# A change to a kernel

A Trainium2 kernel in Tile for eight cores. Each change is traced through the code before it is run; then its result is given, and at the end why.

## The inputs

From the reference program:

~~~python
D_MODEL = 1024
BATCH = 1
SEQ = 512
DEPTH = 2
D_FF = 2816
N_EVEN = (DEPTH + 1) // 2
N_ODD = DEPTH // 2
S5_WIDTH = D_MODEL // 2
S5_GROUP = 16
S5_GROUPS = S5_WIDTH // S5_GROUP
S5_STATE = 64
GLA_HEADS = 4
GLA_DK = D_MODEL // 4 // GLA_HEADS
GLA_DV = D_MODEL // 2 // GLA_HEADS
GLA_RANK = 16
GLA_GATE_NORM = 16.0
RET_HEADS = 8
RET_DK = D_MODEL // RET_HEADS
RET_DV = 2 * D_MODEL // RET_HEADS
ROPE_BASE = 10000.0
CHUNK = 64
EPS = 1e-6
AB_IN = S5_WIDTH + 2 * GLA_HEADS * GLA_DK + 2 * GLA_HEADS * GLA_DV + 2 * GLA_RANK
AB_OUT = S5_WIDTH + GLA_HEADS * GLA_DV
RET_IN = 2 * RET_HEADS * RET_DK + 2 * RET_HEADS * RET_DV
RET_OUT = RET_HEADS * RET_DV
kernel_name = 'hybrid_s5_gla_retention_macaron_encoder'
_first_inputs = setup_float32
_narrow_inputs = setup_float32
~~~

The reference program's inputs, by name, type and shape, before any split over the cores:

~~~text
x: bfloat16 [1, 512, 1024]
ffn1_norm: bfloat16 [2, 1024]
ffn1_w1: bfloat16 [2, 1024, 5632]
ffn1_w2: bfloat16 [2, 2816, 1024]
mix_norm: bfloat16 [2, 1024]
ffn2_norm: bfloat16 [2, 1024]
ffn2_w1: bfloat16 [2, 1024, 5632]
ffn2_w2: bfloat16 [2, 2816, 1024]
ab_w_in: bfloat16 [1, 1024, 2080]
s5_lambda_re: bfloat16 [1, 2, 32, 64]
s5_lambda_im: bfloat16 [1, 2, 32, 64]
s5_b_re: bfloat16 [1, 2, 32, 64, 16]
s5_b_im: bfloat16 [1, 2, 32, 64, 16]
s5_c_re: bfloat16 [1, 2, 32, 16, 64]
s5_c_im: bfloat16 [1, 2, 32, 16, 64]
s5_log_dt: bfloat16 [1, 2, 32]
s5_d: bfloat16 [1, 512]
s5_w_glu: bfloat16 [1, 512, 512]
gla_w_gk: bfloat16 [1, 2, 16, 256]
gla_b_gk: bfloat16 [1, 2, 256]
gla_norm: bfloat16 [1, 512]
ab_w_out: bfloat16 [1, 1024, 1024]
ret_w_in: bfloat16 [1, 1024, 6144]
ret_norm: bfloat16 [1, 2048]
ret_w_out: bfloat16 [1, 2048, 1024]
final_norm: bfloat16 [1024]
~~~

## The kernel

This version passes the check below. Parts that the changes do not touch are left out, as marked.

~~~python
import math
import numpy as np
import ml_dtypes
from concourse import mybir
import concourse.bass as bass
BF = mybir.dt.bfloat16
F32 = mybir.dt.float32
I32 = mybir.dt.int32
ACT = mybir.ActivationFunctionType
OP = mybir.AluOpType
GROUPS = [list(range(8))]
EPS = 1e-6
MAGIC = 12582912.0
TWO_PI = 6.283185
DFF = 352
_dbg = None
def input_shard_spec():
    return {}
def _tables():
    bf = lambda a: np.ascontiguousarray(a.astype(ml_dtypes.bfloat16))
    f32 = lambda a: np.ascontiguousarray(a.astype(np.float32))
    t = {}
    t["ident"] = bf(np.eye(128))
    zin = np.zeros((64, 4, 240))
    for g in range(4):
        for p in range(16):
            zin[16 * g + p, g, 112 + p] = 1
    t["zin"] = bf(zin.reshape(64, 960))
    zout = np.zeros((128, 8, 112))
    for s in range(8):
        for p in range(16):
            zout[16 * s + p, s, 48 + p] = 1
    t["zout"] = bf(zout.reshape(128, 896))
    j = np.arange(128)[:, None]
# ... lines 35 to 40 left out
    kk = np.tile(np.concatenate([np.arange(9), 8 * np.arange(64)])[None], (128, 1))
# ... lines 42 to 57 left out
def kernel(tc, ins, outs):
    nc = tc.nc
    pid = nc.partition_id()
    V, S, T = nc.vector, nc.scalar, nc.tensor
    tabs = {k: nc.inline_tensor(v, name="tab_" + k) for k, v in _tables().items()}
    out = outs[0]
    with tc.sbuf_pool(name="cst", bufs=1) as cst, tc.sbuf_pool(name="wk", bufs=2) as wk, \
            tc.sbuf_pool(name="one", bufs=1) as one, \
            tc.psum_pool(name="pmm", bufs=5) as pmm, tc.psum_pool(name="psm", bufs=3) as psm:
        def P(shape, dt=F32):
            return pmm.tile(shape, dt, name="mm")
        def Q(shape, dt=F32):
            return psm.tile(shape, dt, name="sm")
        def ld(dst, src, eng=None):
            (eng or nc.sync).dma_start(out=dst, in_=src)
        xin = cst.tile([64, 1024], BF, name="xin")
        for hf in range(2):
            ld(xin[hf * 32:(hf + 1) * 32, :], ins["x"][0, bass.ds(pid * 32 + hf * 256, 32), :])
        ident = cst.tile([128, 128], BF, name="ident")
        ld(ident[:], tabs["ident"][:, :], nc.scalar)
        grow = cst.tile([56, 128], BF, name="grow")
        for n, (nm, off) in enumerate((("ffn1_norm", 0), ("mix_norm", 16), ("ffn2_norm", 32))):
            ld(grow[off:off + 16, :], ins[nm][:, :].rearrange("l (c p) -> (l c) p", p=128), nc.scalar)
        ld(grow[48:56, :], ins["final_norm"][:].rearrange("(c p) -> c p", p=128), nc.scalar)
        def load_ffn(i, w1, w2, l):
            a = cst.tile([128, 8, 704], BF, name="w1_%d" % i, tag="w1", bufs=2)
            b = cst.tile([128, 3, 1024], BF, name="w2_%d" % i, tag="w2", bufs=2)
            for h in range(2):
                ld(a[:, :, h * DFF:(h + 1) * DFF],
                   w1[l, :, bass.ds(pid * DFF + h * 2816, DFF)].rearrange("(k p) f -> p k f", p=128))
            ld(b[:, 0:2, :], w2[l, bass.ds(pid * DFF, 256), :].rearrange("(k p) f -> p k f", p=128))
            ld(b[0:96, 2, :], w2[l, bass.ds(pid * DFF + 256, 96), :])
            return a, b
        ffw = [load_ffn(0, ins["ffn1_w1"], ins["ffn1_w2"], 0)]
        lam = []
        for nm in ("s5_lambda_re", "s5_lambda_im"):
            r = cst.tile([128, 2, 2], BF, name=nm)
            for d in range(2):
                ld(r[:, d], ins[nm][0, d, bass.ds(pid * 4, 4), :].rearrange("(gp q) n -> (q n) gp", q=2), nc.scalar)
            lam.append(r)
        ldt = cst.tile([128, 2, 2], BF, name="ldt")
        for q in range(2):
            for d in range(2):
                ld(ldt[q * 64:(q + 1) * 64, d],
                   ins["s5_log_dt"][0, d, bass.ds(pid * 4, 4)].rearrange("(gp q) -> q gp", q=2)[q].partition_broadcast(64),
                   nc.scalar)
        bmat = []
        for nm in ("s5_b_re", "s5_b_im"):
            r = cst.tile([128, 2, 2, 16], BF, name=nm)
            for d in range(2):
                ld(r[:, d], ins[nm][0, d, bass.ds(pid * 4, 4), :, :].rearrange("(gp q) n p -> (q n) gp p", q=2), nc.scalar)
            bmat.append(r)
        cmat = []
        for nm in ("s5_c_re", "s5_c_im"):
            r = cst.tile([16, 2, 4, 64], BF, name=nm)
            for d in range(2):
                ld(r[:, d], ins[nm][0, d, bass.ds(pid * 4, 4), :, :].rearrange("g p n -> p g n"), nc.scalar)
            cmat.append(r)
        dsk = cst.tile([16, 4], BF, name="dsk")
        ld(dsk[:], ins["s5_d"][0, bass.ds(pid * 64, 64)].rearrange("(g p) -> p g", p=16), nc.scalar)
        def const(nm, shape, dt):
            r = cst.tile(shape, dt, name="c_" + nm)
            ld(r[:], tabs[nm][:, :].rearrange("p (a b) -> p a b", a=shape[1]) if len(shape) == 3 else tabs[nm][:, :])
            return r
        kk = const("kk", [128, 73], F32)
        zin = const("zin", [64, 4, 240], BF)
        zout = const("zout", [128, 8, 112], BF)
        masks = const("masks", [128, 2, 128], BF)
        scan0 = const("scan0", [128, 512], F32)
        h0 = pid // 2
        win = ins["ab_w_in"]
        wa = cst.tile([128, 8, 544], BF, name="wa")
        def wa_ld(c0, n, off):
            ld(wa[:, :, c0:c0 + n], win[0, :, bass.ds(off, n)].rearrange("(k p) f -> p k f", p=128))
        for rep in range(2):
            wa_ld(rep * 64, 64, h0 * 64 + 512)
            wa_ld(128 + rep * 64, 64, h0 * 64 + 768)
        wa_ld(256, 64, pid * 64)
        wa_ld(320, 32, 2048)
        wa_ld(352, 64, pid * 64 + 1024)
        wa_ld(416, 64, h0 * 256 - pid * 64 + 1088)
        wa_ld(480, 64, pid * 64 + 1536)
        wgk = cst.tile([128, 128], BF, name="wgk")
        nc.gpsimd.memset(wgk[:], 0.0)
        bgk = cst.tile([128, 1], BF, name="bgk")
        for d in range(2):
            ld(wgk[64 + 16 * d:80 + 16 * d, d * 64:(d + 1) * 64], ins["gla_w_gk"][0, d, :, bass.ds(h0 * 64, 64)], nc.scalar)
            ld(bgk[d * 64:(d + 1) * 64, :], ins["gla_b_gk"][0, d, bass.ds(h0 * 64, 64)].unsqueeze(1), nc.scalar)
        gnr = cst.tile([64, 1], BF, name="gnr")
        ld(gnr[:], ins["gla_norm"][0, bass.ds(pid * 64, 64)].unsqueeze(1), nc.scalar)
        wglu = cst.tile([128, 8, 512], BF, name="wglu", tag="bigB")
        ld(wglu[64:128], ins["s5_w_glu"][0].rearrange("(r p) f -> p r f", p=64))
        wab = cst.tile([128, 8, 1024], BF, name="wab", tag="bigA")
        ld(wab[0:64], ins["ab_w_out"][0, 512:1024, :].rearrange("(r p) f -> p r f", p=64))
        ld(wab[64:128], ins["ab_w_out"][0, 0:512, :].rearrange("(r p) f -> p r f", p=64))
        ffw.append(load_ffn(1, ins["ffn2_w1"], ins["ffn2_w2"], 0))
        ffw.append(load_ffn(2, ins["ffn1_w1"], ins["ffn1_w2"], 1))
        wr = cst.tile([128, 8, 768], BF, name="wr", tag="bigA")
        for c0, n, off in ((0, 128, pid * 128), (128, 128, pid * 128 + 1024), (256, 256, pid * 256 + 2048),
                           (512, 256, pid * 256 + 4096)):
            ld(wr[:, :, c0:c0 + n], ins["ret_w_in"][0, :, bass.ds(off, n)].rearrange("(k p) f -> p k f", p=128))
        cosT = const("cos", [128, 512], F32)
        sinT = const("sin", [128, 512], F32)
        dec = cst.tile([128, 4, 512], BF, name="dec")
        ld(dec[:], tabs["decay"][bass.ds(pid * 128, 128), :].rearrange("p (a b) -> p a b", a=4))
        wro = cst.tile([128, 2, 1024], BF, name="wro", tag="bigB")
        ld(wro[:], ins["ret_w_out"][0, bass.ds(pid * 256, 256), :].rearrange("(k p) f -> p k f", p=128))
        rnr = cst.tile([128, 2], BF, name="rnr")
        ld(rnr[:], ins["ret_norm"][0, bass.ds(pid * 256, 256)].rearrange("(k p) -> p k", p=128), nc.scalar)
        ffw.append(load_ffn(3, ins["ffn2_w1"], ins["ffn2_w2"], 1))
        ones = cst.tile([128, 128], BF, name="ones")
        V.memset(ones[:], 1.0 / 1024)
        xT = cst.tile([128, 2, 8, 32], F32, name="xT")
# ... lines 171 to 173 left out
        for hf in range(2):
# ... lines 175 to 177 left out
        gain = cst.tile([128, 56], F32, name="gain")
        V.tensor_copy(gain[:], gps[:])
        def rsqrt(src, n, scale, tag):
            m = wk.tile([128, n], F32, name="rq_m" + tag)
            y = wk.tile([128, n], F32, name="rq_y" + tag)
            t = wk.tile([128, n], F32, name="rq_t" + tag)
            V.tensor_scalar(m[:], src, scale, EPS, OP.mult, OP.add)
            V.tensor_scalar(y[:].bitcast(I32), m[:].bitcast(I32), 1, None, OP.logical_shift_right)
            V.tensor_scalar(y[:].bitcast(I32), y[:].bitcast(I32), -1.0, 1597463007.0, OP.mult, OP.add)
            for a, b in ((-0.5, 1.5), (-0.5, 1.5), (-0.5, 1.5)):
                V.tensor_tensor(t[:], y[:], y[:], OP.mult)
                V.scalar_tensor_tensor(t[:], t[:], a, m[:], OP.mult, OP.mult)
                V.scalar_tensor_tensor(y[:], t[:], b, y[:], OP.add, OP.mult)
            return y
        def norm(hf, gi):
            sq = wk.tile([128, 256], BF, name="sq")
            xv = xT[:, hf].rearrange("p c t -> p (c t)")
            S.activation(sq[:], xv, ACT.Square)
            ms = Q([128, 32])
            for c in range(8):
                T.matmul(ms[:], ones[:], sq[:, c * 32:(c + 1) * 32], start=c == 0, stop=c == 7)
            xg = wk.tile([128, 8, 32], F32, name="xg")
            V.tensor_tensor(xg[:], xT[:, hf], gain[:, gi * 8:gi * 8 + 8].unsqueeze(2).to_broadcast([128, 8, 32]), OP.mult)
            r = rsqrt(ms[:], 32, 1.0, "n")
            h = wk.tile([128, 8, 32], BF, name="hn%d" % hf, bufs=1)
            V.tensor_tensor(h[:], xg[:], r[:].unsqueeze(1).to_broadcast([128, 8, 32]), OP.mult)
            return h
        def bcast(dst, src, **kw):
            with tc.collective(replica_groups=GROUPS, shared_outs=[dst], sems=1) as cc:
                (r,) = cc.sems
                inc = cc.remote_dma_broadcast_einops(dst, src, remote_sem=r, **kw)
                cc.wait_inc(r, inc, acquire=[dst])
        def gather(hf, gi):
            h = norm(hf, gi)
            ev = wk.tile([128, 8, 8, 32], BF, name="ev%d" % hf, bufs=1)
            bcast(ev[:], h[:], repeat="R p c t -> S p c R t")
            return ev
        def scatter(hf, part, scale):
            ss = wk.tile([128, 256], BF, name="ss%d" % hf, bufs=1)
            with tc.collective(replica_groups=GROUPS, shared_outs=[ss[:]], shared_ins=[part[:]], sems=1) as cc:
                (r,) = cc.sems
                inc = cc.remote_dma_broadcast_einops(ss[:], part[:], remote_sem=r, reduce="R p S f -> S p f", op=OP.add)
                cc.wait_inc(r, inc, acquire=[ss[:]], acquire_for_writing=[part[:]])
            xv = xT[:, hf].rearrange("p c t -> p (c t)")
            V.scalar_tensor_tensor(xv, ss[:], scale, xv, OP.mult, OP.add)
        def project_out(hf, w, kts, rhs, scale):
            part = wk.tile([128, 8, 8, 32], BF, name="part%d" % hf, bufs=1)
            for mp in range(4):
                ps = P([128, 2, 256])
                for u in range(2):
                    m = mp * 2 + u
                    for kt, kn in enumerate(kts):
                        T.matmul(ps[:, u, :], w[0:kn, kt, m * 128:(m + 1) * 128], rhs[0:kn, kt, :],
                                 start=kt == 0, stop=kt == len(kts) - 1)
                dst = part[:, :, mp * 2:mp * 2 + 2, :].rearrange("p s m t -> p m s t")
                src = ps[:].rearrange("p m (s t) -> p m s t", s=8)
                for u in range(2):
                    if (mp + u) % 2:
                        S.activation(dst[:, u], src[:, u], ACT.Copy)
                    else:
                        V.tensor_copy(dst[:, u], src[:, u])
            scatter(hf, part[:].rearrange("p s m t -> p s (m t)"), scale)
        def ffn(hf, ev, w):
            w1, w2 = w
            hid = wk.tile([128, 3, 256], BF, name="hid%d" % hf, bufs=1)
            for mt, mn in enumerate((128, 128, 96)):
                ps = P([128, 2, 256])
                for u in range(2):
                    for c in range(8):
                        T.matmul(ps[0:mn, u, :], w1[:, c, u * DFF + mt * 128:u * DFF + mt * 128 + mn],
                                 ev[:, c, :, :], start=c == 0, stop=c == 7)
                sg = wk.tile([128, 256], F32, name="sg")
                S.activation(sg[0:mn], ps[0:mn, 0, :], ACT.Silu)
                V.tensor_tensor(hid[0:mn, mt, :], sg[0:mn], ps[0:mn, 1, :], OP.mult)
            project_out(hf, w2, (128, 128, 96), hid, 0.5)
        def ffn_block(evs, i):
            for hf in range(2):
                ffn(hf, evs[hf], ffw[i])
        def s5_prepare():
            pt = {}
            f = lambda nm, shape, dt=F32: one.tile(shape, dt, name="s5_" + nm)
            dt_ = f("dt", [128, 4])
            fl = lambda t: t[:].rearrange("p a b -> p (a b)")
            S.activation(dt_[:], fl(ldt), ACT.Exp)
            lr = f("lr", [128, 4])
            V.tensor_scalar(lr[:], fl(lam[0]), -1e-4, None, OP.min)
            li = f("li", [128, 4])
            V.tensor_copy(li[:], fl(lam[1]))
            zr = f("zr", [128, 4])
            V.tensor_tensor(zr[:], lr[:], dt_[:], OP.mult)
            zi = f("zi", [128, 4])
            V.tensor_tensor(zi[:], li[:], dt_[:], OP.mult)
            def frac(dst, src, n):
                rr = one.tile(list(src.shape), F32, name="s5_fr%d" % n, tag="s5_fr%d" % min(n, 1))
                V.tensor_scalar(rr[:], src, MAGIC, MAGIC, OP.add, OP.subtract)
                V.tensor_tensor(dst, src, rr[:], OP.subtract)
            u0 = f("u0", [128, 4])
            V.tensor_scalar(u0[:], zi[:], 1.0 / (2 * math.pi), None, OP.mult)
# ... lines 276 to 334 left out
            wv = one.tile([128, 4, 2, 8, 16], BF, name="s5_wv", tag="s5_wv")
# ... lines 336 to 349 left out
            WV = f("WV", [128, 4, 2, 128], BF)
# ... lines 351 to 363 left out
            CA = f("CA", [128, 4, 2, 9, 16], BF)
# ... lines 365 to 410 left out
            TG = f("TG", [128, 4, 128], BF)
# ... lines 412 to 416 left out
            SN = f("SN", [128, 2, 4, 64])
# ... lines 418 to 429 left out
        def s5_core(pt, us, snd):
            up = P([128, 4, 64])
            for g in range(4):
                for s in range(8):
                    T.matmul(up[:, g, :], zin[:, g, 112 - 16 * s:240 - 16 * s],
                             us[:].rearrange("p (c s) -> p s c", s=8)[:, s, :], start=s == 0, stop=s == 7)
            U = one.tile([128, 4, 64], BF, name="U")
            S.activation(U[:], up[:], ACT.Copy)
            vp = P([128, 2, 4, 64])
            for dg in range(4):
                d, gp = divmod(dg, 2)
                for q in range(2):
                    for g2 in range(2):
                        g = gp * 2 + g2
                        rhs = U[:, g, :] if d == 0 else U[:, g, ::-1]
                        T.matmul(vp[g2 * 64:g2 * 64 + 64, q, dg, :], pt["WV"][:, dg, q, g2 * 64:g2 * 64 + 64], rhs,
                                 start=True, stop=True)
            f = lambda nm, shape, dt=F32: one.tile(shape, dt, name="s5c_" + nm)
            a = one.tile([128, 2, 4, 64], F32, name="s5c_a", tag="s5_wv")
            b = f("b", [128, 2, 4, 64])
            cb = pt["C"].unsqueeze(1).to_broadcast([128, 2, 4, 64])
            for q in range(2):
                V.tensor_tensor(a[:, q], vp[:, q], pt["C"], OP.mult)
                V.tensor_tensor(b[:, q], vp[:, 1 - q], pt["SN"][:, q], OP.mult)
            V.tensor_tensor(a[:], a[:], b[:], OP.add)
            z = f("z", [128, 2, 4, 64])
            fl = lambda t: t[:].rearrange("p a b c -> p (a b c)")
            V.tensor_tensor_scan(fl(z), fl(pt["rho"]), fl(a), 0.0, OP.mult, OP.add)
            for q in range(2):
                V.tensor_tensor(a[:, q], z[:, q], pt["C"], OP.mult)
                V.tensor_tensor(b[:, q], z[:, 1 - q], pt["SN"][:, q], OP.mult)
            xs = pt["xs"]
            for q in range(2):
                V.tensor_tensor(xs[:, q, :, 1:65], a[:, q], b[:, q], OP.subtract)
            yps = []
            Y = one.tile([128, 4, 64], BF, name="Y")
            for g2 in range(2):
                rows = slice(g2 * 64, g2 * 64 + 64)
                yp = P([128, 2, 64])
                for gp in range(2):
                    g = gp * 2 + g2
                    T.matmul(yp[:, gp, :], pt["TG"][:, g, :], U[:, g, :], start=True, stop=False)
                    for d in range(2):
                        dg = d * 2 + gp
                        k0 = 1 if d == 0 else 0
                        for q in range(2):
                            rhs = xs[rows, q, dg, 0:64] if d == 0 else xs[rows, q, dg, 63::-1]
                            T.matmul(yp[:, gp, :], pt["CA"][rows, dg, q, k0:k0 + 8, :].rearrange("p k q -> p (k q)"), rhs,
                                     start=False, stop=d == 1 and q == 1)
                V.tensor_copy(Y[:].rearrange("p (gp g2) c -> p g2 gp c", g2=2)[:, g2], yp[:])
            yt = P([128, 512])
            for s in range(8):
                for g in range(4):
                    T.matmul(yt[64:128, :].rearrange("p (c s) -> p s c", s=8)[:, s, :], zout[:, s, 48 - 16 * g:112 - 16 * g],
                             Y[:, g, :], start=g == 0, stop=g == 3)
            for hf in range(2):
                S.activation(snd[64:128, :, hf, :], yt[64:128, hf * 256:(hf + 1) * 256].rearrange("p (s t) -> p s t", s=8),
                             ACT.Gelu_apprx_tanh)
        def mixer_ab(evs, pt):
            q_ps, k_ps, t_ps = P([128, 512]), P([128, 512]), P([128, 512])
            for hf in range(2):
                for ps, c0, n in ((t_ps, 256, 96), (q_ps, 0, 128), (k_ps, 128, 128)):
                    for c in range(8):
                        T.matmul(ps[0:n, hf * 256:(hf + 1) * 256], wa[:, c, c0:c0 + n], evs[hf][:, c, :, :],
                                 start=c == 0, stop=c == 7)
            us = one.tile([64, 512], BF, name="us")
            S.activation(us[:], t_ps[0:64, :], ACT.Copy)
            glo = one.tile([128, 512], BF, name="glo")
            V.tensor_copy(glo[64:96, :], t_ps[64:96, :])
            q_sb = one.tile([128, 512], F32, name="q_sb", tag="q_sb")
            V.tensor_copy(q_sb[:], q_ps[:])
            k_sb = one.tile([128, 512], F32, name="k_sb", tag="k_sb")
            S.activation(k_sb[:], k_ps[:], ACT.Copy)
            z_ps = P([128, 512])
            T.matmul(z_ps[:], wgk[64:96, :], glo[64:96, :], start=True, stop=True)
            nbg = one.tile([128, 1], F32, name="nbg")
            V.tensor_scalar(nbg[:], bgk[:], -1.0, None, OP.mult)
            sp = one.tile([128, 512], F32, name="sp", tag="sp")
            S.activation(sp[:], z_ps[:], ACT.Softplus, bias=nbg[:], scale=-1.0)
            v_sb = one.tile([128, 4, 128], BF, name="v_sb")
            sog = one.tile([128, 4, 64], F32, name="sog")
            ogs = one.tile([128, 4, 64], F32, name="ogs")
            for tp in range(2):
                ps = P([128, 2, 192])
                for u in range(2):
                    for c in range(8):
                        T.matmul(ps[:, u, :], evs[tp][:, c, u * 4:u * 4 + 4, :].rearrange("p r t -> p (r t)"), wa[:, c, 352:544],
                                 start=c == 0, stop=c == 7)
                V.tensor_copy(v_sb[:, tp * 2:tp * 2 + 2, :], ps[:, :, 0:128])
# ... lines 519 to 521 left out
            Pc = one.tile([128, 512], F32, name="Pc", tag="Pc")
            V.tensor_tensor_scan(Pc[0:64, :], scan0[0:64, :], sp[0:64, :], 0.0, OP.mult, OP.add)
            V.tensor_tensor_scan(Pc[64:128, ::-1], scan0[64:128, ::-1], sp[64:128, ::-1], 0.0, OP.mult, OP.add)
            E = one.tile([128, 3, 512], F32, name="E")
            S.activation(E[:, 0, :], Pc[:], ACT.Exp, scale=-1.0 / 16)
            S.activation(E[:, 1, :], Pc[:], ACT.Exp, scale=1.0 / 16)
            dc = one.tile([128, 8], F32, name="dc")
            S.activation(dc[0:64, :], Pc[0:64, 63::64], ACT.Exp, scale=-1.0 / 16)
            S.activation(dc[64:128, :], Pc[64:128, 0::64], ACT.Exp, scale=-1.0 / 16)
            PL = one.tile([128, 512], F32, name="PL", tag="sp")
# ... lines 532 to 536 left out
            qd = one.tile([128, 512], BF, name="qd")
            ki = one.tile([128, 512], BF, name="ki")
            kd = one.tile([128, 512], BF, name="kd")
# ... lines 540 to 545 left out
            kdt = one.tile([128, 4, 128], BF, name="kdt")
            S.activation(kdt[:], kt_ps[:], ACT.Copy)
            sf_ps, sb_ps = P([128, 4, 128]), P([128, 4, 128])
            for tt in range(4):
                cs_ = slice(tt * 128, (tt + 1) * 128)
                T.matmul(sf_ps[:, tt, :], ki[0:64, cs_], qd[0:64, cs_], start=True, stop=True)
                T.matmul(sb_ps[:, tt, :], ki[64:128, cs_], qd[64:128, cs_], start=True, stop=True)
            smf = one.tile([128, 4, 128], BF, name="smf")
            smb = one.tile([128, 4, 128], BF, name="smb")
            V.tensor_tensor(smf[:], sf_ps[:], masks[:, 0, :].unsqueeze(1).to_broadcast([128, 4, 128]), OP.mult)
            V.tensor_tensor(smb[:], sb_ps[:], masks[:, 1, :].unsqueeze(1).to_broadcast([128, 4, 128]), OP.mult)
            kvp = [P([128, 4, 128]) for _ in range(2)]
            for c in range(8):
                r0 = 64 * (c % 2)
                T.matmul(kvp[c % 2][:, c // 2, :], kdt[r0:r0 + 64, c // 2, :], v_sb[r0:r0 + 64, c // 2, :], start=True, stop=True)
            st = one.tile([128, 8, 128], F32, name="st", tag="st")
            sb = one.tile([128, 8, 128], BF, name="stb")
            V.memset(sb[0:64, 0, :], 0.0)
            V.memset(sb[64:128, 7, :], 0.0)
            for n in range(7):
                for rows, c, c1 in ((slice(0, 64), n, n + 1), (slice(64, 128), 7 - n, 6 - n)):
                    kv = kvp[c % 2][rows, c // 2, :]
                    if n == 0:
                        V.tensor_copy(st[rows, c1, :], kv)
                    else:
                        V.scalar_tensor_tensor(st[rows, c1, :], st[rows, c, :], dc[rows, c:c + 1], kv, OP.mult, OP.add)
                    S.activation(sb[rows, c1, :], st[rows, c1, :], ACT.Copy)
            o_ps = P([128, 4, 128])
# ... lines 574 to 580 left out
            ss = one.tile([128, 4], F32, name="gss")
            junk = one.tile([128, 128], F32, name="junk")
# ... lines 583 to 585 left out
            gg = one.tile([128, 4, 64], BF, name="gg")
# ... lines 587 to 591 left out
            snd = one.tile([128, 8, 2, 32], BF, name="snd")
            gnf = one.tile([64, 1], F32, name="gnf")
            V.tensor_copy(gnf[:], gnr[:])
            for hf in range(2):
                V.tensor_scalar(snd[0:64, :, hf, :],
                                gt_ps[:, hf * 2:hf * 2 + 2, :].rearrange("p a (s t) -> p (a s) t", t=32),
                                gnf[:], None, OP.mult)
            s5_core(pt, us, snd)
            rcv = one.tile([128, 8, 64], BF, name="rcv")
            bcast(rcv[:], snd[:].rearrange("p s h t -> p s (h t)"), rearrange="R p S f -> S p R f")
            gl_ps = P([128, 8, 64])
            for rp in range(8):
                for r in range(8):
                    T.matmul(gl_ps[64:128, rp, :], wglu[64:128, r, rp * 64:(rp + 1) * 64], rcv[64:128, r, :],
                             start=r == 0, stop=r == 7)
            th = one.tile([128, 8, 64], F32, name="gth", tag="sp")
            S.activation(th[64:128], gl_ps[64:128], ACT.Tanh, scale=0.5)
            rc2 = one.tile([128, 8, 64], BF, name="rc2")
            V.scalar_tensor_tensor(rc2[64:128], th[64:128], 1.0, rcv[64:128], OP.add, OP.mult)
            V.tensor_copy(rc2[0:64], rcv[0:64])
            xo = P([128, 8, 64])
            for m in range(8):
                for r in range(8):
                    T.matmul(xo[:, m, :], wab[:, r, m * 128:(m + 1) * 128], rc2[:, r, :], start=r == 0, stop=r == 7)
            for hf in range(2):
                V.scalar_tensor_tensor(xT[:, hf], xo[:, :, hf * 32:(hf + 1) * 32], 0.5, xT[:, hf], OP.mult, OP.add)
        def mixer_ret(evs):
            qk = one.tile([128, 2, 512], BF, name="qkr", tag="Pc")
            v_sb = one.tile([128, 4, 256], BF, name="rv", tag="q_sb")
            sog = one.tile([128, 4, 256], BF, name="rsog", tag="k_sb")
            for hf in range(2):
                cs_ = slice(hf * 256, (hf + 1) * 256)
                ps = P([128, 2, 256])
                for u in range(2):
                    for c in range(8):
                        T.matmul(ps[:, u, :], wr[:, c, u * 128:(u + 1) * 128], evs[hf][:, c, :, :],
                                 start=c == 0, stop=c == 7)
                a = wk.tile([128, 2, 256], F32, name="rota", bufs=1)
                b = wk.tile([128, 2, 256], F32, name="rotb", bufs=1)
                bc = lambda t, r: t[r, cs_].unsqueeze(1).to_broadcast([r.stop - r.start, 2, 256])
                V.tensor_tensor(a[:], ps[:], bc(cosT, slice(0, 128)), OP.mult)
                lo, hi = slice(0, 64), slice(64, 128)
                V.tensor_tensor(b[lo], ps[hi], bc(sinT, hi), OP.mult)
                V.tensor_tensor(b[hi], ps[lo], bc(sinT, lo), OP.mult)
                V.tensor_tensor(qk[:, :, cs_], a[:], b[:], OP.add)
                for u in range(2):
                    tt = hf * 2 + u
                    pv = P([128, 512])
                    for c in range(8):
                        T.matmul(pv[:], evs[hf][:, c, u * 4:u * 4 + 4, :].rearrange("p r t -> p (r t)"), wr[:, c, 256:768],
                                 start=c == 0, stop=c == 7)
                    V.tensor_copy(v_sb[:, tt, :], pv[:, 0:256])
                    S.activation(sog[:, tt, :], pv[:, 256:512], ACT.Silu)
            stb = one.tile([128, 4, 512], BF, name="rst", tag="st")
            for jt in range(4):
                sps = P([128, 512])
                T.matmul(sps[:], qk[:, 1, jt * 128:(jt + 1) * 128], qk[:, 0, :], start=True, stop=True)
                V.tensor_tensor(stb[:, jt, :], sps[:], dec[:, jt, :], OP.mult)
            rn = one.tile([128, 2], F32, name="rn")
            V.tensor_copy(rn[:], rnr[:])
            for hf in range(2):
                ops = P([128, 2, 256])
                ss = wk.tile([128, 2], F32, name="rss")
                junk = wk.tile([128, 256], F32, name="rjunk", bufs=1)
                for u in range(2):
                    it = hf * 2 + u
                    for jt in range(4):
                        T.matmul(ops[:, u, :], stb[:, jt, it * 128:(it + 1) * 128], v_sb[:, jt, :], start=jt == 0, stop=jt == 3)
                    S.activation(junk[:], ops[:, u, :], ACT.Square, accum_out=ss[:, u:u + 1])
                r2 = rsqrt(ss[:], 2, 1.0 / 256, "r")
                gg = wk.tile([128, 2, 256], BF, name="rgg", bufs=1)
                tps = P([128, 2, 256], BF)
                for u in range(2):
                    V.scalar_tensor_tensor(gg[:, u, :], ops[:, u, :], r2[:, u:u + 1], sog[:, hf * 2 + u, :], OP.mult, OP.mult)
                    for vt in range(2):
                        T.transpose(tps[:, vt, u * 128:(u + 1) * 128], gg[:, u, vt * 128:(vt + 1) * 128], ident[:])
                oT = wk.tile([128, 2, 256], BF, name="roT", bufs=1)
                for vt in range(2):
                    V.tensor_scalar(oT[:, vt, :], tps[:, vt, :], rn[:, vt:vt + 1], None, OP.mult)
                project_out(hf, wro, (128, 128), oT, 1.0)
        dbg = (lambda i: _dbg("x%d" % i, xT[:].rearrange("p h c t -> p h (c t)"))) if _dbg else (lambda i: None)
        evs = [gather(hf, 0) for hf in range(2)]
        pt = s5_prepare()
        ffn_block(evs, 0)
        dbg(0)
        evs = [gather(hf, 2) for hf in range(2)]
        mixer_ab(evs, pt)
        dbg(1)
        evs = [gather(hf, 4) for hf in range(2)]
        ffn_block(evs, 1)
        dbg(2)
        evs = [gather(hf, 1) for hf in range(2)]
        ffn_block(evs, 2)
        dbg(3)
        evs = [gather(hf, 3) for hf in range(2)]
        mixer_ret(evs)
        dbg(4)
        evs = [gather(hf, 5) for hf in range(2)]
        ffn_block(evs, 3)
        dbg(5)
        for hf in range(2):
            h = norm(hf, 6)
# ... lines 694 to 696 left out
            fs = wk.tile([32, 1024], BF, name="fs", bufs=1)
            V.tensor_copy(fs[:], fp[:])
            fin = wk.tile([32, 8, 1024], BF, name="fin", bufs=1)
            bcast(fin[:], fs[:], repeat="R p f -> S p R f")
            nc.sync.dma_start(out=out[0, hf * 256:(hf + 1) * 256, :].rearrange("(r p) d -> p r d", p=32), in_=fin[:])
~~~

## The check

Each version is built for the chip and then run in the instruction-level simulator with its race detector on. The run must end, and the outputs must be finite and agree with the reference within bounds. A version can fail by a data race, a semaphore race, a deadlock, NaN or inf, wrong values, a read of memory that it has not written, or a refusal by the build. The simulator fills memory that was never written with NaN and refuses most reads of bytes that still belong to an earlier tile. Tile gives a tile its slot at its first write; tiles of one tag take their slots in the order in which the code first writes them, while other ready work may be reordered; a deadlock over slots is found when the kernel is built.

## Change 1, to the kernel above

~~~diff
--- before.py
+++ after.py
@@ -13,6 +13,7 @@
 MAGIC = 12582912.0
 TWO_PI = 6.283185
 DFF = 352
+PUMP = 360
 _dbg = None
 def input_shard_spec():
     return {}
@@ -79,92 +80,116 @@
         for n, (nm, off) in enumerate((("ffn1_norm", 0), ("mix_norm", 16), ("ffn2_norm", 32))):
             ld(grow[off:off + 16, :], ins[nm][:, :].rearrange("l (c p) -> (l c) p", p=128), nc.scalar)
         ld(grow[48:56, :], ins["final_norm"][:].rearrange("(c p) -> c p", p=128), nc.scalar)
-        def load_ffn(i, w1, w2, l):
-            a = cst.tile([128, 8, 704], BF, name="w1_%d" % i, tag="w1", bufs=2)
-            b = cst.tile([128, 3, 1024], BF, name="w2_%d" % i, tag="w2", bufs=2)
-            for h in range(2):
-                ld(a[:, :, h * DFF:(h + 1) * DFF],
-                   w1[l, :, bass.ds(pid * DFF + h * 2816, DFF)].rearrange("(k p) f -> p k f", p=128))
-            ld(b[:, 0:2, :], w2[l, bass.ds(pid * DFF, 256), :].rearrange("(k p) f -> p k f", p=128))
-            ld(b[0:96, 2, :], w2[l, bass.ds(pid * DFF + 256, 96), :])
+        pieces = []
+        def later(dst, src):
+            n = 2
+            for d in dst.shape:
+                n *= d
+            pieces.append((dst, src, n))
+        def pump(kb, gate=None):
+            left = kb * 1024
+            while pieces and left > 0:
+                dst, src, n = pieces.pop(0)
+                dma = nc.sync.dma_start(out=dst, in_=src)
+                if gate is not None:
+                    tc.add_manual_dep(dma.ins, gate.ins.name,
+                                      mybir.DependencyInfo(mybir.DependencyClass.Sync, mybir.DependencyReason.DATA),
+                                      reason="pace loads")
+                left -= n
+        def tile_ffn(i):
+            return (cst.tile([128, 8, 704], BF, name="w1_%d" % i, tag="w1", bufs=2),
+                    cst.tile([128, 3, 1024], BF, name="w2_%d" % i, tag="w2", bufs=2))
+        def load_ffn(i, w1, w2, l, step=4):
+            a, b = tile_ffn(i)
+            for k in range(0, 8, step):
+                for h in range(2):
+                    later(a[:, k:k + step, h * DFF:(h + 1) * DFF],
+                          w1[l, k * 128:(k + step) * 128, bass.ds(pid * DFF + h * 2816, DFF)].rearrange("(k p) f -> p k f", p=128))
+            for k in range(2):
+                later(b[:, k, :], w2[l, bass.ds(pid * DFF + k * 128, 128), :])
+            later(b[0:96, 2, :], w2[l, bass.ds(pid * DFF + 256, 96), :])
             return a, b
-        ffw = [load_ffn(0, ins["ffn1_w1"], ins["ffn1_w2"], 0)]
+        ffw = [load_ffn(0, ins["ffn1_w1"], ins["ffn1_w2"], 0, 8)]
+        pump(1 << 20)
+        def const(nm, shape, dt):
+            r = cst.tile(shape, dt, name="c_" + nm)
+            later(r[:], tabs[nm][:, :].rearrange("p (a b) -> p a b", a=shape[1]) if len(shape) == 3 else tabs[nm][:, :])
+            return r
+        h0 = pid // 2
+        win = ins["ab_w_in"]
+        wa = cst.tile([128, 8, 544], BF, name="wa")
+        def wa_ld(c0, n, off):
+            later(wa[:, :, c0:c0 + n], win[0, :, bass.ds(off, n)].rearrange("(k p) f -> p k f", p=128))
+        wa_ld(0, 64, h0 * 64 + 512)
+        wa_ld(128, 64, h0 * 64 + 768)
+        wa_ld(256, 64, pid * 64)
+        wa_ld(320, 32, 2048)
+        wa_ld(352, 64, pid * 64 + 1024)
+        wa_ld(416, 64, h0 * 256 - pid * 64 + 1088)
+        wa_ld(480, 64, pid * 64 + 1536)
         lam = []
         for nm in ("s5_lambda_re", "s5_lambda_im"):
             r = cst.tile([128, 2, 2], BF, name=nm)
             for d in range(2):
-                ld(r[:, d], ins[nm][0, d, bass.ds(pid * 4, 4), :].rearrange("(gp q) n -> (q n) gp", q=2), nc.scalar)
+                later(r[:, d], ins[nm][0, d, bass.ds(pid * 4, 4), :].rearrange("(gp q) n -> (q n) gp", q=2))
             lam.append(r)
         ldt = cst.tile([128, 2, 2], BF, name="ldt")
         for q in range(2):
             for d in range(2):
-                ld(ldt[q * 64:(q + 1) * 64, d],
-                   ins["s5_log_dt"][0, d, bass.ds(pid * 4, 4)].rearrange("(gp q) -> q gp", q=2)[q].partition_broadcast(64),
-                   nc.scalar)
+                later(ldt[q * 64:(q + 1) * 64, d],
+                      ins["s5_log_dt"][0, d, bass.ds(pid * 4, 4)].rearrange("(gp q) -> q gp", q=2)[q].partition_broadcast(64))
+        kk = const("kk", [128, 73], F32)
         bmat = []
         for nm in ("s5_b_re", "s5_b_im"):
             r = cst.tile([128, 2, 2, 16], BF, name=nm)
             for d in range(2):
-                ld(r[:, d], ins[nm][0, d, bass.ds(pid * 4, 4), :, :].rearrange("(gp q) n p -> (q n) gp p", q=2), nc.scalar)
+                later(r[:, d], ins[nm][0, d, bass.ds(pid * 4, 4), :, :].rearrange("(gp q) n p -> (q n) gp p", q=2))
             bmat.append(r)
         cmat = []
         for nm in ("s5_c_re", "s5_c_im"):
             r = cst.tile([16, 2, 4, 64], BF, name=nm)
             for d in range(2):
-                ld(r[:, d], ins[nm][0, d, bass.ds(pid * 4, 4), :, :].rearrange("g p n -> p g n"), nc.scalar)
+                later(r[:, d], ins[nm][0, d, bass.ds(pid * 4, 4), :, :].rearrange("g p n -> p g n"))
             cmat.append(r)
         dsk = cst.tile([16, 4], BF, name="dsk")
-        ld(dsk[:], ins["s5_d"][0, bass.ds(pid * 64, 64)].rearrange("(g p) -> p g", p=16), nc.scalar)
-        def const(nm, shape, dt):
-            r = cst.tile(shape, dt, name="c_" + nm)
-            ld(r[:], tabs[nm][:, :].rearrange("p (a b) -> p a b", a=shape[1]) if len(shape) == 3 else tabs[nm][:, :])
-            return r
-        kk = const("kk", [128, 73], F32)
+        later(dsk[:], ins["s5_d"][0, bass.ds(pid * 64, 64)].rearrange("(g p) -> p g", p=16))
+        wgk = cst.tile([128, 128], BF, name="wgk")
+        nc.gpsimd.memset(wgk[:], 0.0)
+        bgk = cst.tile([128, 1], BF, name="bgk")
+        for d in range(2):
+            later(wgk[64 + 16 * d:80 + 16 * d, d * 64:(d + 1) * 64], ins["gla_w_gk"][0, d, :, bass.ds(h0 * 64, 64)])
+            later(bgk[d * 64:(d + 1) * 64, :], ins["gla_b_gk"][0, d, bass.ds(h0 * 64, 64)].unsqueeze(1))
+        gnr = cst.tile([64, 1], BF, name="gnr")
+        later(gnr[:], ins["gla_norm"][0, bass.ds(pid * 64, 64)].unsqueeze(1))
         zin = const("zin", [64, 4, 240], BF)
         zout = const("zout", [128, 8, 112], BF)
         masks = const("masks", [128, 2, 128], BF)
         scan0 = const("scan0", [128, 512], F32)
-        h0 = pid // 2
-        win = ins["ab_w_in"]
-        wa = cst.tile([128, 8, 544], BF, name="wa")
-        def wa_ld(c0, n, off):
-            ld(wa[:, :, c0:c0 + n], win[0, :, bass.ds(off, n)].rearrange("(k p) f -> p k f", p=128))
-        for rep in range(2):
-            wa_ld(rep * 64, 64, h0 * 64 + 512)
-            wa_ld(128 + rep * 64, 64, h0 * 64 + 768)
-        wa_ld(256, 64, pid * 64)
-        wa_ld(320, 32, 2048)
-        wa_ld(352, 64, pid * 64 + 1024)
-        wa_ld(416, 64, h0 * 256 - pid * 64 + 1088)
-        wa_ld(480, 64, pid * 64 + 1536)
-        wgk = cst.tile([128, 128], BF, name="wgk")
-        nc.gpsimd.memset(wgk[:], 0.0)
-        bgk = cst.tile([128, 1], BF, name="bgk")
-        for d in range(2):
-            ld(wgk[64 + 16 * d:80 + 16 * d, d * 64:(d + 1) * 64], ins["gla_w_gk"][0, d, :, bass.ds(h0 * 64, 64)], nc.scalar)
-            ld(bgk[d * 64:(d + 1) * 64, :], ins["gla_b_gk"][0, d, bass.ds(h0 * 64, 64)].unsqueeze(1), nc.scalar)
-        gnr = cst.tile([64, 1], BF, name="gnr")
-        ld(gnr[:], ins["gla_norm"][0, bass.ds(pid * 64, 64)].unsqueeze(1), nc.scalar)
         wglu = cst.tile([128, 8, 512], BF, name="wglu", tag="bigB")
-        ld(wglu[64:128], ins["s5_w_glu"][0].rearrange("(r p) f -> p r f", p=64))
         wab = cst.tile([128, 8, 1024], BF, name="wab", tag="bigA")
-        ld(wab[0:64], ins["ab_w_out"][0, 512:1024, :].rearrange("(r p) f -> p r f", p=64))
-        ld(wab[64:128], ins["ab_w_out"][0, 0:512, :].rearrange("(r p) f -> p r f", p=64))
-        ffw.append(load_ffn(1, ins["ffn2_w1"], ins["ffn2_w2"], 0))
-        ffw.append(load_ffn(2, ins["ffn1_w1"], ins["ffn1_w2"], 1))
+        n_ab0 = len(pieces)
+        for k in (0, 4):
+            later(wglu[64:128, k:k + 4], ins["s5_w_glu"][0, k * 64:k * 64 + 256, :].rearrange("(r p) f -> p r f", p=64))
+        for lo, off in ((0, 512), (64, 0)):
+            for k in range(0, 8, 2):
+                later(wab[lo:lo + 64, k:k + 2],
+                      ins["ab_w_out"][0, off + k * 64:off + k * 64 + 128, :].rearrange("(r p) f -> p r f", p=64))
+        ffw.append(load_ffn(1, ins["ffn2_w1"], ins["ffn2_w2"], 0, 4))
+        cosT = const("cos", [128, 512], F32)
+        sinT = const("sin", [128, 512], F32)
+        dec = cst.tile([128, 4, 512], BF, name="dec")
+        later(dec[:], tabs["decay"][bass.ds(pid * 128, 128), :].rearrange("p (a b) -> p a b", a=4))
+        rnr = cst.tile([128, 2], BF, name="rnr")
+        later(rnr[:], ins["ret_norm"][0, bass.ds(pid * 256, 256)].rearrange("(k p) -> p k", p=128))
+        ffw.append(load_ffn(2, ins["ffn1_w1"], ins["ffn1_w2"], 1, 4))
         wr = cst.tile([128, 8, 768], BF, name="wr", tag="bigA")
         for c0, n, off in ((0, 128, pid * 128), (128, 128, pid * 128 + 1024), (256, 256, pid * 256 + 2048),
                            (512, 256, pid * 256 + 4096)):
-            ld(wr[:, :, c0:c0 + n], ins["ret_w_in"][0, :, bass.ds(off, n)].rearrange("(k p) f -> p k f", p=128))
-        cosT = const("cos", [128, 512], F32)
-        sinT = const("sin", [128, 512], F32)
-        dec = cst.tile([128, 4, 512], BF, name="dec")
-        ld(dec[:], tabs["decay"][bass.ds(pid * 128, 128), :].rearrange("p (a b) -> p a b", a=4))
+            later(wr[:, :, c0:c0 + n], ins["ret_w_in"][0, :, bass.ds(off, n)].rearrange("(k p) f -> p k f", p=128))
         wro = cst.tile([128, 2, 1024], BF, name="wro", tag="bigB")
-        ld(wro[:], ins["ret_w_out"][0, bass.ds(pid * 256, 256), :].rearrange("(k p) f -> p k f", p=128))
-        rnr = cst.tile([128, 2], BF, name="rnr")
-        ld(rnr[:], ins["ret_norm"][0, bass.ds(pid * 256, 256)].rearrange("(k p) -> p k", p=128), nc.scalar)
-        ffw.append(load_ffn(3, ins["ffn2_w1"], ins["ffn2_w2"], 1))
+        for k in range(2):
+            later(wro[:, k, :], ins["ret_w_out"][0, bass.ds(pid * 256 + k * 128, 128), :])
+        ffw.append(load_ffn(3, ins["ffn2_w1"], ins["ffn2_w2"], 1, 4))
         ones = cst.tile([128, 128], BF, name="ones")
         V.memset(ones[:], 1.0 / 1024)
         xT = cst.tile([128, 2, 8, 32], F32, name="xT")
@@ -182,9 +207,8 @@
             y = wk.tile([128, n], F32, name="rq_y" + tag)
             t = wk.tile([128, n], F32, name="rq_t" + tag)
             V.tensor_scalar(m[:], src, scale, EPS, OP.mult, OP.add)
-            V.tensor_scalar(y[:].bitcast(I32), m[:].bitcast(I32), 1, None, OP.logical_shift_right)
-            V.tensor_scalar(y[:].bitcast(I32), y[:].bitcast(I32), -1.0, 1597463007.0, OP.mult, OP.add)
-            for a, b in ((-0.5, 1.5), (-0.5, 1.5), (-0.5, 1.5)):
+            V.tensor_scalar(y[:].bitcast(I32), m[:].bitcast(I32), -0.5, 1595932665.0, OP.mult, OP.add)
+            for a, b in ((-0.703952253, 1.6819141), (-0.5, 1.5)):
                 V.tensor_tensor(t[:], y[:], y[:], OP.mult)
                 V.scalar_tensor_tensor(t[:], t[:], a, m[:], OP.mult, OP.mult)
                 V.scalar_tensor_tensor(y[:], t[:], b, y[:], OP.add, OP.mult)
@@ -202,19 +226,19 @@
             h = wk.tile([128, 8, 32], BF, name="hn%d" % hf, bufs=1)
             V.tensor_tensor(h[:], xg[:], r[:].unsqueeze(1).to_broadcast([128, 8, 32]), OP.mult)
             return h
-        def bcast(dst, src, **kw):
-            with tc.collective(replica_groups=GROUPS, shared_outs=[dst], sems=1) as cc:
+        def bcast(dst, src, stream, **kw):
+            with tc.collective(replica_groups=GROUPS, shared_outs=[dst], sems=1, stream=stream) as cc:
                 (r,) = cc.sems
                 inc = cc.remote_dma_broadcast_einops(dst, src, remote_sem=r, **kw)
                 cc.wait_inc(r, inc, acquire=[dst])
         def gather(hf, gi):
             h = norm(hf, gi)
             ev = wk.tile([128, 8, 8, 32], BF, name="ev%d" % hf, bufs=1)
-            bcast(ev[:], h[:], repeat="R p c t -> S p c R t")
+            bcast(ev[:], h[:], "AB"[hf], repeat="R p c t -> S p c R t")
             return ev
         def scatter(hf, part, scale):
             ss = wk.tile([128, 256], BF, name="ss%d" % hf, bufs=1)
-            with tc.collective(replica_groups=GROUPS, shared_outs=[ss[:]], shared_ins=[part[:]], sems=1) as cc:
+            with tc.collective(replica_groups=GROUPS, shared_outs=[ss[:]], shared_ins=[part[:]], sems=1, stream="AB"[hf]) as cc:
                 (r,) = cc.sems
                 inc = cc.remote_dma_broadcast_einops(ss[:], part[:], remote_sem=r, reduce="R p S f -> S p f", op=OP.add)
                 cc.wait_inc(r, inc, acquire=[ss[:]], acquire_for_writing=[part[:]])
@@ -248,11 +272,14 @@
                                  ev[:, c, :, :], start=c == 0, stop=c == 7)
                 sg = wk.tile([128, 256], F32, name="sg")
                 S.activation(sg[0:mn], ps[0:mn, 0, :], ACT.Silu)
-                V.tensor_tensor(hid[0:mn, mt, :], sg[0:mn], ps[0:mn, 1, :], OP.mult)
+                g = V.tensor_tensor(hid[0:mn, mt, :], sg[0:mn], ps[0:mn, 1, :], OP.mult)
+                pump(PUMP, g)
             project_out(hf, w2, (128, 128, 96), hid, 0.5)
-        def ffn_block(evs, i):
+        def ffn_block(evs, i, gi):
             for hf in range(2):
                 ffn(hf, evs[hf], ffw[i])
+                if gi is not None:
+                    evs[hf] = gather(hf, gi)
         def s5_prepare():
             pt = {}
             f = lambda nm, shape, dt=F32: one.tile(shape, dt, name="s5_" + nm)
@@ -486,6 +513,8 @@
                 S.activation(snd[64:128, :, hf, :], yt[64:128, hf * 256:(hf + 1) * 256].rearrange("p (s t) -> p s t", s=8),
                              ACT.Gelu_apprx_tanh)
         def mixer_ab(evs, pt):
+            for c0 in (0, 128):
+                nc.gpsimd.tensor_copy(wa[:, :, c0 + 64:c0 + 128], wa[:, :, c0:c0 + 64])
             q_ps, k_ps, t_ps = P([128, 512]), P([128, 512]), P([128, 512])
             for hf in range(2):
                 for ps, c0, n in ((t_ps, 256, 96), (q_ps, 0, 128), (k_ps, 128, 128)):
@@ -598,7 +627,7 @@
                                 gnf[:], None, OP.mult)
             s5_core(pt, us, snd)
             rcv = one.tile([128, 8, 64], BF, name="rcv")
-            bcast(rcv[:], snd[:].rearrange("p s h t -> p s (h t)"), rearrange="R p S f -> S p R f")
+            bcast(rcv[:], snd[:].rearrange("p s h t -> p s (h t)"), "A", rearrange="R p S f -> S p R f")
             gl_ps = P([128, 8, 64])
             for rp in range(8):
                 for r in range(8):
@@ -615,7 +644,7 @@
                     T.matmul(xo[:, m, :], wab[:, r, m * 128:(m + 1) * 128], rc2[:, r, :], start=r == 0, stop=r == 7)
             for hf in range(2):
                 V.scalar_tensor_tensor(xT[:, hf], xo[:, :, hf * 32:(hf + 1) * 32], 0.5, xT[:, hf], OP.mult, OP.add)
-        def mixer_ret(evs):
+        def mixer_ret(evs, gi):
             qk = one.tile([128, 2, 512], BF, name="qkr", tag="Pc")
             v_sb = one.tile([128, 4, 256], BF, name="rv", tag="q_sb")
             sog = one.tile([128, 4, 256], BF, name="rsog", tag="k_sb")
@@ -669,25 +698,22 @@
                 for vt in range(2):
                     V.tensor_scalar(oT[:, vt, :], tps[:, vt, :], rn[:, vt:vt + 1], None, OP.mult)
                 project_out(hf, wro, (128, 128), oT, 1.0)
+                evs[hf] = gather(hf, gi)
         dbg = (lambda i: _dbg("x%d" % i, xT[:].rearrange("p h c t -> p h (c t)"))) if _dbg else (lambda i: None)
         evs = [gather(hf, 0) for hf in range(2)]
+        ffn_block(evs, 0, 2)
+        dbg(0)
         pt = s5_prepare()
-        ffn_block(evs, 0)
-        dbg(0)
-        evs = [gather(hf, 2) for hf in range(2)]
         mixer_ab(evs, pt)
         dbg(1)
         evs = [gather(hf, 4) for hf in range(2)]
-        ffn_block(evs, 1)
+        ffn_block(evs, 1, 1)
         dbg(2)
-        evs = [gather(hf, 1) for hf in range(2)]
-        ffn_block(evs, 2)
+        ffn_block(evs, 2, 3)
         dbg(3)
-        evs = [gather(hf, 3) for hf in range(2)]
-        mixer_ret(evs)
+        mixer_ret(evs, 5)
         dbg(4)
-        evs = [gather(hf, 5) for hf in range(2)]
-        ffn_block(evs, 3)
+        ffn_block(evs, 3, None)
         dbg(5)
         for hf in range(2):
             h = norm(hf, 6)
@@ -697,5 +723,5 @@
             fs = wk.tile([32, 1024], BF, name="fs", bufs=1)
             V.tensor_copy(fs[:], fp[:])
             fin = wk.tile([32, 8, 1024], BF, name="fin", bufs=1)
-            bcast(fin[:], fs[:], repeat="R p f -> S p R f")
+            bcast(fin[:], fs[:], "AB"[hf], repeat="R p f -> S p R f")
             nc.sync.dma_start(out=out[0, hf * 256:(hf + 1) * 256, :].rearrange("(r p) d -> p r d", p=32), in_=fin[:])
~~~

### Trace

1. The diff, in order:
- `PUMP = 360` is a new number.
- The load section: `ld` becomes `later`, which appends to `pieces`, and `pump(kb, gate)` issues them on `nc.sync` with an optional Sync edge. Tiles touched are w1/w2 (2 slots each), wa, lam, ldt, kk, bmat, cmat, dsk, wgk, bgk, gnr, zin, zout, masks, scan0, wglu/wro (bigB), wab/wr (bigA), cos, sin, dec, rnr. The second copies of the q and k columns of wa are no longer loaded. `n_ab0` is new.
- `rsqrt`: one integer step instead of two, two refinements instead of three.
- `bcast`, `gather` and `scatter` gain a stream, "A" or "B".
- `ffn` calls `pump(PUMP, g)` after each hid piece, and `ffn_block` gathers the next ev per half.
- `mixer_ab` starts with two GpSimd copies inside wa, and its bcast uses "A".
- `mixer_ret` gathers inside its last loop.
- The main order: `s5_prepare` moves after block 0, and the gathers move into the blocks.
- The final bcast takes a stream.

2. Load section, first trip. `load_ffn(0, ..., 8)` queues 2 w1 pieces and 3 w2 pieces. `pump(1 << 20)` sets left to 2^30 bytes and empties the list, with no gate. Block 0's weights are therefore written before `ffn(0)`. Everything declared afterwards waits in `pieces`, and the only later callers of `pump` are the three per `ffn` call, six per block. Are those calls early enough for each reader?

3. The queue after that first pump, with n = 2 × the product of the dst shape:
- wa: 131072, 131072, 131072, 65536, 131072, 131072, 131072.
- lam 4×512, ldt 4×256, kk 18688, bmat 4×8192, cmat 4×8192, dsk 128, wgk and bgk 4352 together, gnr 128: 91904 in all.
- zin 122880, zout 229376, masks 65536, scan0 131072.
- wglu 2×262144.
- wab 8×262144: four pieces for rows 0-63 (k = 0, 2, 4, 6), then four for rows 64-127.
- ffw[1]: 4×360448, 2×262144, 196608.
F32 tables are counted at half their bytes, which only makes a pump issue more. It does not delay a piece.

4. Block 0 by hand; each pump has left = 368640.
- Pump 1: three wa pieces, 393216.
- Pump 2: 65536 + 3×131072 = 458752; wa's loads are all issued.
- Pump 3: 91904 + 122880 = 214784, which is below the limit, then zout makes 444160.
- Pump 4: 65536 + 131072 + 262144 = 458752; this ends with wglu k 0-3.
- Pump 5: wglu k 4-7 and wab rows 0-63, k 0-1: 524288.
- Pump 6: wab rows 0-63, k 2-3 and k 4-5: 524288.
Block 0 ends with five wab pieces still in the list: rows 0-63 for k 6-7, and rows 64-127 for every k.

5. Does anything issue those five before wab is read? After `ffn_block(evs, 0, 2)` come `s5_prepare()` and `mixer_ab(evs, pt)`. `pump` is a name created by this diff, and no hunk adds a call inside `s5_prepare`, `s5_core` or `mixer_ab`. The left-out lines there are unchanged, so they cannot contain one. `n_ab0 = len(pieces)` is stored and never used by any printed or changed line. `mixer_ab` then runs `T.matmul(xo[:, m, :], wab[:, r, m * 128:(m + 1) * 128], rc2[:, r, :], ...)`. At m = 0, r = 0 it takes all 128 partitions of wab, and rows 64-127 have no writer in the program before it. At r = 6 rows 0-63 lack one too. A dependency tracker can order a read only behind writes already traced; the late DMAs are traced later and, at best, become write-after-read. The bytes are unwritten on every schedule.

6. The same question for block 1. `ffn(0, evs[0], ffw[1])` begins with matmuls on `w1[:, c, ...]`, while its first `pump` comes after the first `V.tensor_tensor(hid...)`. At that point no piece of w1_1 has been issued, since the list still starts with wab's fourth piece. w1_1 has had no write at all. This is a second instance of the same fault, later in program order, and it is certain too.

7. Readers served by block 0: lam, ldt, kk, bmat, cmat and dsk are issued in pump 3, ahead of the moved `s5_prepare`. zin, zout, masks, scan0, wgk, bgk, gnr and wglu are issued by pump 5. These readers are covered, subject to the left-out lines.

8. The wa copies: `nc.gpsimd.tensor_copy(wa[:, :, c0 + 64:c0 + 128], wa[:, :, c0:c0 + 64])` uses SBUF on both sides, legal for GpSimd. Source columns 0-63 and 128-191 come from pump 1. The copies are traced before the q and k matmuls that read columns 0-255, and source and destination do not overlap. Each core rewrites only its own 16 partitions. Columns 64-127 and 192-255 get the same data as the removed `rep` = 1 loads.

9. `rsqrt`: y = 1595932665 − i/2 replaces the shift and subtract. It reads m as I32 and writes y as I32; the DVE computes in fp32, so the seed is off by at most some hundreds of units in 2^30, which is negligible. The first refinement is y(1.6819141 − 0.703952253·m·y²), a tuned step, and the second is the ordinary Newton step. The relative error stays far below bf16 rounding.

10. Gathers per half: after `ffn(0)`, its scatter has updated `xT[:, 0]`, and `gather(0, gi)` overwrites ev0, which only half 0's finished matmuls read. In `mixer_ret` every use of evs lies in the first loop, before the gathers. The values are the same as with the old order. The remote writes of streams "A" and "B" are waited on by their own semaphores; the Trainium skill does not say how the streams map to queues, and nothing printed shows a shared count.

11. Gate edges: `g` of a block precedes the DMAs it gates, and those DMAs serve later tiles in the intended plan. For block 1, w1_1's load is gated on a `g` whose matmul already read w1_1, in keeping with step 6. In program order this makes no cycle, because the read is traced with no writer to depend on. Tag bigA keeps its order: wab's pieces all precede wr's.

12. Weighing. At least two certain reads lack a preceding writer: wab rows 64-127 in `mixer_ab`, and all of w1_1 in block 1. Either the builder objects to the unwritten tile w1_1 or the simulator reaches wab first; both amount to reading memory never written. The forecast is a failure by a read of unwritten memory.

Verdict before the run: it reads memory that it has not written, or goes out of bounds (chance of passing: 2 in 100).

### Result

The version read memory that it had not written, or went out of bounds.

~~~text
concourse.bass_interp.WorkerFailure: Worker process crashed during simulation: 1 (exit code 1), 3 (exit code 1), 5 (exit code 1), 7 (exit code 1), 8 (exit code 1)
Worker 1 raised RuntimeError: Attempt to read data for sbuf tensor wab_152 (id: 29) accessed memory that's partially uninitialized
(The other workers' errors are in this exception's `raised`, and on stderr.)
~~~

## Trying a fix

Step 5 found this: worker 1's "wab_152 (id: 29)" is "partially uninitialized" because five of wab's eight pieces stay queued. Step 6 names the hidden twin, `w1_1`. Both need a call of `pump` between block 0 and the `xo` matmuls, covering 1280 KB plus 2112 KB.

~~~diff
--- before.py
+++ after.py
@@ -582,5 +582,6 @@
             smf = one.tile([128, 4, 128], BF, name="smf")
             smb = one.tile([128, 4, 128], BF, name="smb")
-            V.tensor_tensor(smf[:], sf_ps[:], masks[:, 0, :].unsqueeze(1).to_broadcast([128, 4, 128]), OP.mult)
+            gate = V.tensor_tensor(smf[:], sf_ps[:], masks[:, 0, :].unsqueeze(1).to_broadcast([128, 4, 128]), OP.mult)
+            pump(3392, gate)
             V.tensor_tensor(smb[:], sb_ps[:], masks[:, 1, :].unsqueeze(1).to_broadcast([128, 4, 128]), OP.mult)
             kvp = [P([128, 4, 128]) for _ in range(2)]
~~~

3392 KB is exactly five wab pieces and all seven of `ffw[1]`. Block 1's six pumps then issue the tables, `ffw[2]` and three wr pieces; block 2's issue the last wr piece, wro and `ffw[3]`, so every later reader has its writers. The gate reads nothing of wab or `w1_1`, so it makes no cycle. The remaining risk is a fault in the streams or gathers that the crash hid; a pass is likely. Chance of passing: 87 in 100.

The patched version passed the check.

The run confirms that wab and block 1's weights now have writers before their readers; it was not run on a chip. The patch cures the fault and keeps the paced queue. "Both need a call of `pump`" before the `xo` matmuls holds for wab; `w1_1` needs its loads only before block 1. The gate holds back these twelve loads until `smf` is made. The 3392 KB are counted for `PUMP = 360` and these piece sizes; with a smaller `PUMP` a reader could be left without its load.

## Why change 1 failed

The rule comes from the check's list, and the code shows the breach: bytes must be written before they are read. `later` only appends to `pieces`; a load exists once `pump` issues it. In the first kernel `ld` issued every wab load where it stood, so nothing depended on a byte budget.

A chip would be harmed (not run): by the code no load of the five queued pieces precedes the read, so for those rows the matmuls would take whatever SBUF held.

The trace in hindsight. The forecast was right. Step 5 decided it, resting on the counts of steps 3 and 4, and these hold when recounted.

The result settles step 12's doubt whether the builder would object to w1_1: the build went through and, in the one message printed, worker 1 stopped at wab in the simulator. Step 6's second fault is real by the code, but the printed message does not show it; block 1 comes after that read. The patched version does not have it, because `pump(3392, gate)` also issues the loads of `ffw[1]` before block 1 reads them. Step 7 rests partly on left-out lines and says so.

To carry over. When loads issued on the spot become a queue drained by a byte budget, add up the pieces issued before each tile's first reader, and check that some call drains the queue on the path between.
